# A change to a kernel

A Trainium2 kernel in raw Bass. Each change is traced through the code before it is run; then its result is given, and at the end why.

## The inputs

From the reference program:

~~~python
D_MODEL = 1024
BATCH = 1
SEQ = 1024
DEPTH = 1
HG_HEADS = 4
HG_DK = 128
HG_DV = 128
HG_WIDTH = HG_HEADS * HG_DK
HG_CHUNK = 64
DA_HEADS = 4
DA_HEAD = 64
DA_VDIM = 2 * DA_HEAD
DA_QK_WIDTH = DA_HEADS * 2 * DA_HEAD
DA_WIDTH = DA_HEADS * DA_VDIM
Q_BLOCK = 128
ROPE_THETA = 10000.0
N_GROUPS = 4
EXPERTS_PER_GROUP = 8
N_EXPERTS = N_GROUPS * EXPERTS_PER_GROUP
TOP_K = 2
D_FF_EXPERT = 512
MOE_BLOCK = 128
EPS = 1e-6
IN_COLS = 4 * HG_WIDTH + 2 * DA_QK_WIDTH + DA_WIDTH + 2 * D_MODEL
HEAD_DIM = 64
MIX_WIDTH = D_MODEL
A_HEADS = (MIX_WIDTH // 2) // HEAD_DIM
A_KV_HEADS = 2
A_GROUP = A_HEADS // A_KV_HEADS
B_HEADS = (MIX_WIDTH // 2) // HEAD_DIM
WINDOW = 128
BLOCK = 128
D_FF = 4 * D_MODEL
A_Q_W = A_HEADS * HEAD_DIM
A_KV_W = A_KV_HEADS * HEAD_DIM
B_W = B_HEADS * HEAD_DIM
IN_SPLITS = tuple(np.cumsum([A_Q_W, A_KV_W, A_KV_W, B_W, B_W, B_W]).tolist())
IN_WIDTH = A_Q_W + 2 * A_KV_W + 3 * B_W + B_HEADS
_drawn_inputs = setup_inputs
def setup_inputs(seed=0):
    out = dict(first_inputs(seed))
    for name, value in second_inputs(seed + 1).items():
        if name != "x":
            out[name + "_2"] = value
    return out
def setup_inputs(seed=0):
    import zlib
    import numpy as np
    out = dict(_drawn_inputs(seed))
    spreads = {}
    factors = {'hg_out_norm': 3.116,
     'b_router_group': 3.491,
     'attn_norm_g_2': 5.658,
     'q_norm_a_2': 8.0,
     'k_norm_a_2': 8.0,
     'sink_logits_2': 193.978,
     'q_norm_b_2': 8.0,
     'k_norm_b_2': 8.0,
     'mlp_norm_g_2': 3.506}
    for name, (base, spread) in spreads.items():
        noise = np.random.default_rng([zlib.crc32(name.encode()), seed]).standard_normal(out[name].shape)
        drawn = base * np.exp(spread * noise) if base else spread * noise
        out[name] = __import__('jax').numpy.asarray(drawn.astype(out[name].dtype))
    for name, factor in factors.items():
        out[name] = (out[name] * factor).astype(out[name].dtype)
    return out
~~~

## The kernel

This version passes the check below. Parts that the changes do not touch are left out, as marked.

~~~python
from contextlib import ExitStack
import math
import numpy as np
import concourse.bass as bass
import concourse.mybir as mybir
from concourse.alu_op_type import AluOpType as ALU
ACT = mybir.ActivationFunctionType
AX = mybir.AxisListType
F32, F32R, BF16, I32 = mybir.dt.float32, mybir.dt.float32r, mybir.dt.bfloat16, mybir.dt.int32
P = 128
S, D = 1024, 1024
NT, ND = S // P, D // P
N = 512
# ... lines 14 to 19 left out
NG, NE8, NE = 4, 8, 32
FF = 512
TOPK = 2
NBLK = (S * TOPK + NE * (P - 1)) // P
NBLK += NBLK % 2
NSLOT_BLK = NBLK + 2
NOWHERE = 4096
Y_LOW = 16
HD, AH, AKV, BH = 64, 8, 2, 8
# ... lines 29 to 31 left out
RING = 4
# ... lines 33 to 38 left out
    def then(ins):
        eng.wait_ge(sem, done(ins))
# ... lines 41 to 49 left out
        self.nc, self.base, self.n = nc, base, 0
    def at(self, name, kb, shape, dt=F32):
        self.n += 1
        return self.nc.alloc_sbuf_tensor_at(f"{name}_{self.n}", list(shape), dt, offset=self.base + (int(kb * KB) + 31) // 32 * 32)
RINGS, CONST, ACTS, FREE, XRES = 0, 24, 32, 96, 175
class Env:
    def __init__(self, nc, ctx, dram):
        self.nc, self.ctx, self.d, self.nsem = nc, ctx, dram, 0
        base = (nc.sbuf_base + 31) // 32 * 32
        ctx.enter_context(nc.sbuf_tensor("arena", [P, 207 * KB // 4], F32))
        self.mem = Mem(nc, base)
        self.pair = [ctx.enter_context(nc.psum_tensor(f"banks{i}", [P, 2 * N], F32)) for i in range(4)]
        self.bank = [self.pair[i // 2][:, i % 2 * N:i % 2 * N + N] for i in range(8)]
        at = self.mem.at
# ... lines 64 to 69 left out
        self.ident = at("ident", CONST, [P, P])
# ... lines 71 to 74 left out
    def sem(self, name):
        self.nsem += 1
        self.sems.append(self.nc.alloc_semaphore(name=f"{name}_{self.nsem}"))
        return self.sems[-1]
# ... lines 79 to 82 left out
def keep_clock(pe, v, bank, n):
    for _ in range(n):
        pe.matmul(v.bank[bank][:, 0:P], v.ident[:, :], v.ident[:, :], start=True, stop=True)
# ... lines 86 to 88 left out
class FirstColumns:
    BETWEEN = 3
    def __init__(self, v, w, cols, gain, raw_kb, hi_kb, lo_kb, gain_kb, small_kb, ready, free, link_name):
        at, sem = v.mem.at, v.sem
        self.v, self.w, self.gain, self.cols, self.ready, self.free = v, w, gain, cols, ready, free
        self.raw = [at(f"first_raw{i}", kb, [P, ND // 2, N]) for i, kb in enumerate(raw_kb)]
        self.hi, self.lo = at("first_hi", hi_kb, [P, ND, N], F32R), at("first_lo", lo_kb, [P, ND, N], F32R)
# ... lines 96 to 98 left out
        self.hi_done, self.lo_done = sem("first_hi_done"), sem("first_lo_done")
        self.rows_in = [sem(f"rows_in{t}") for t in range(NT)]
# ... lines 101 to 114 left out
    def low(self, dve, ks):
        for k in ks:
            dve.wait_ge(self.hi_done, k + 1)
            dve.tensor_tensor(self.lo[:, k, :], self.raw_of(k), self.hi[:, k, :].bitcast(F32), ALU.subtract).then_inc(self.lo_done, 1)
# ... lines 119 to 160 left out
    def multiply(self, pe, t):
        rows_ = slice(t * P, (t + 1) * P)
        hi, lo, out = self.v.act_hi, self.v.act_lo, self.v.bank[t % 2][:, :]
# ... lines 164 to 166 left out
        for k in range(ND):
            if t == 0:
                pe.wait_ge(self.lo_done, k + 1)
            pe.matmul(out, hi[:, k, rows_], self.hi[:, k, :], start=(k == 0), stop=False)
            pe.matmul(out, hi[:, k, rows_], self.lo[:, k, :], start=False, stop=False)
            mm = pe.matmul(out, lo[:, k, rows_], self.hi[:, k, :], start=False, stop=(k == ND - 1))
            if k == (self.BETWEEN if t else self.BETWEEN_FIRST) and t + 1 < NT:
# ... lines 174 to 186 stand in the diff
        self.copy = copy
        self.junk = v.mem.at("junk", FREE + 64, [P, D])
    def xs(self, t):
        return self.v.xres[:, t, :]
    def sync(self, sp):
        def rows_(t):
            sp.dma_start(self.v.xres[:, t, :], self.v.d["x"][t * P:(t + 1) * P, :]).then_inc(self.rows_in[t], 16)
# ... lines 194 to 221 left out
    def vector(self, dve):
        _, then = chain(dve, self.link)
# ... lines 224 to 228 left out
        for t in range(1, NT):
            if t + 1 < NT:
                self.norm(dve, then, t + 1, self.xs(t + 1))
            self.act_low(dve, t)
# ... lines 233 to 239 stand in the diff
                         v.sem("bank_ready"), v.sem("bank_free"), "block2_link")
        at = v.mem.at
# ... lines 242 to 259 stand in the diff
            act.wait_ge(self.squared, t)
# ... lines 261 to 263 left out
    def scalar(self, act):
# ... lines 265 to 267 left out
        for t in range(NT):
# ... lines 269 to 272 left out
            if t:
# ... lines 274 to 286 stand in the diff
            ins.then_inc(self.added, 1)
# ... lines 288 to 297 left out
    def __init__(self, kind, parts, cols, act, k, first, last, b0=0, rows_=(0, NT)):
        self.rows_ = rows_
        self.kind, self.parts, self.cols, self.act, self.k = kind, parts, cols, act, k
        self.first, self.last, self.b0 = first, last, b0
        self.after = None
        self.units = range(*rows_) if kind == "nat" else range(2 * (cols // P))
class Ring:
    def __init__(self, v, cols=N):
        self.v, self.cols = v, cols
        self.landed = [v.sem(f"w_landed{i}") for i in range(RING)]
        self.hi_done, self.lo_done = v.sem("w_hi_done"), v.sem("w_lo_done")
# ... lines 309 to 325 left out
class LastColumns:
    BETWEEN = 5
    def __init__(self, v, w, gain, act, raw_kb, hi_kb, lo_kb, gain_kb, junk_kb, xs_kb, start, free, freed, xs=4, junk_dt=F32):
        at, sem = v.mem.at, v.sem
# ... lines 330 to 332 left out
        self.hi, self.lo = at("last_hi", hi_kb, [P, ND, N], F32R), at("last_lo", lo_kb, [P, ND, N], F32R)
# ... lines 334 to 338 left out
        self.hi_done, self.lo_done = sem("last_hi_done"), sem("last_lo_done")
        self.out_done, self.added, self.squared = sem("last_out"), sem("last_added"), sem("last_squared")
        self.ms_done, self.rt_done, self.xs_done, self.turned = sem("ms_done"), sem("rt_done"), sem("xs_done"), sem("turned")
    def load(self, sp):
        for s, count in self.start:
# ... lines 344 to 352 left out
    def low(self, pool):
        for k in range(ND):
            pool.wait_ge(self.hi_done, k + 1)
            pool.tensor_tensor(self.lo[:, k, :], self.raw[:, k, :], self.hi[:, k, :].bitcast(F32), ALU.subtract).then_inc(self.lo_done, 1)
    def multiply(self, pe, t, between=None):
        hi, lo = self.act
# ... lines 359 to 449 left out
    nc, sem = v.nc, v.sem
    started = RING if ring else 0
    ring = ring or Ring(v)
    landed, hi_done, lo_done, used = ring.landed, ring.hi_done, ring.lo_done, sem("w_used")
# ... lines 454 to 459 left out
        def _(sp):
            def load(sp, i):
                if i >= RING:
                    sp.wait_ge(lo_done, i - RING + 1)
                for ap, c0, c1 in turns[i][0].parts:
                    sp.dma_start(v.w_raw[:, i % RING, c0:c1], ap).then_inc(landed[i % RING], 16)
            if head:
                head.sync(sp)
            if prelude:
                prelude.sync(sp)
            if sp_before:
                sp_before(sp)
            for i, (tile, units, n) in enumerate(turns):
                if i >= started:
                    load(sp, i)
                for f in sp_steps.get(n, ()):
                    f(sp)
            if tail:
                tail.sync(sp)
        count, arrived, spent, n_used, n_banks = [0] * RING, [], [], 0, NT if head else 0
# ... lines 480 to 509 left out
        def _(pool):
            def low(pool, i):
                cols = turns[i][0].cols
                pool.wait_ge(hi_done, i + 1)
                pool.tensor_tensor(v.w_lo[:, i % RING, :cols], v.w_raw[:, i % RING, :cols],
                                   v.w_hi[:, i % RING, :cols].bitcast(F32), ALU.subtract).then_inc(lo_done, 1)
            if head:
                head.gpsimd(pool)
            for i, (tile, units, n) in enumerate(turns):
                if i >= started:
                    low(pool, i)
                for f in pool_steps.get(n, ()):
                    pool.wait_ge(lo_done, n + 1)
                    f(pool)
            if pool_after:
                pool_after(pool)
            if tail:
                tail.gpsimd(pool)
        @block.vector
        def _(dve):
            if head:
                head.vector(dve)
            if prelude:
                prelude.vector(dve)
            dve_program(dve)
            if tail:
                tail.vector(dve)
# ... lines 537 to 587 left out
        at, sem = v.mem.at, v.sem
# ... lines 589 to 623 left out
    half = HD // 2
# ... lines 625 to 639 left out
    at = v.mem.at
# ... lines 641 to 652 left out
        at, sem = v.mem.at, v.sem
# ... lines 654 to 658 left out
        self.hi = [at(f"gate_hi{i}", RINGS + 8 + 4 * i, [P, ND, P], F32R) for i in range(2)]
        self.lo = [at(f"gate_lo{i}", RINGS + 16 + 4 * i, [P, ND, P], F32R) for i in range(2)]
        self.staged = at("gate_staged", CONST + 2, [P, 2, N])
        self.landed = [sem(f"gate_w_landed{i}") for i in range(2)]
        self.hi_done, self.lo_done = sem("gate_hi_done"), sem("gate_lo_done")
        self.ready, self.read = sem("gate_ready"), sem("gate_read")
# ... lines 665 to 689 left out
    def low(self, pool, b):
        pool.wait_ge(self.hi_done, b + 1)
        pool.tensor_tensor(self.lo_of(b), self.raw_of(b), self.hi_of(b).bitcast(F32), ALU.subtract).then_inc(self.lo_done, 1)
# ... lines 693 to 717 left out
        b, half = divmod(n, 2)
# ... lines 719 to 721 left out
    nc, at, sem, d = v.nc, v.mem.at, v.sem, v.d
# ... lines 723 to 728 left out
    index = {name: g for g, name in enumerate(order)}
# ... lines 730 to 756 left out
        for half in range(2):
# ... lines 758 to 796 left out
        done, then = chain(dve, link)
# ... lines 798 to 803 left out
        def norm(name, heads, gain, before, meanwhile=None):
# ... lines 805 to 841 left out
        at, sem = v.mem.at, v.sem
# ... lines 843 to 908 left out
    nc, at, sem, d = v.nc, v.mem.at, v.sem, v.d
# ... lines 910 to 924 left out
    v.hg_kept, v.rows_in = sem("hg_kept"), sem("qk_rows_in")
# ... lines 926 to 934 left out
        def _(sp):
            gates.load(sp, 1)
            for b in range(HG_BLOCKS):
                gates.load(sp, b + 2)
                if b == HG_BLOCKS - 2:
                    sp.dma_start(v.dq_rows[:, :], d["dq"][0:P, :]).then_inc(v.rows_in, 16)
                    sp.dma_start(v.dk_rows[:, :], d["dk"][0:P, :]).then_inc(v.rows_in, 16)
                for n in (2 * b, 2 * b + 1):
                    gates.store(sp, n)
# ... lines 944 to 1003 left out
        def _(pool):
            pool.memset(scT[:, :, :, :], 0.0).then_inc(zero, 1)
            gates.low(pool, 1)
            for h in range(HG_H):
                gates.low(pool, h + 2)
                pool.wait_ge(ops, 4 * h + 2)
                pool.dma_start(by_tile(v.hqT[:, h, :]), d["hog"][:, h * HG_D:(h + 1) * HG_D].rearrange("(t p) c -> p t c", p=P)).then_inc(hog_in[h], 16)
            gates.low(pool, 6)
            gates.low(pool, 7)
            gates.low(pool, 8)
            for h in range(HG_H):
                pool.wait_ge(normed, h + 1)
                pool.dma_start(d["o_hg"][:, h * HG_D:(h + 1) * HG_D].rearrange("(t p) c -> p t c", p=P), head(v.hv, h)).then_inc(v.hg_kept, 16)
# ... lines 1017 to 1152 left out
        mm = pe.matmul(pair[:, c], q_both, k_both[:, c], start=False, stop=(c.stop < nk))
    return pe.matmul(pair[:, nk - P:nk], v.ident_bf[:, :], v.mask_bf[:, :], start=False, stop=True)
def diff_attention_stage(v):
    nc, at, sem, d = v.nc, v.mem.at, v.sem, v.d
# ... lines 1157 to 1184 left out
    scored, maxed, exped, mixed = sem("scored"), sem("maxed"), sem("exped"), sem("mixed")
# ... lines 1186 to 1324 left out
        def _(pool):
            for i in range(2):
                for a in range(2):
                    pool.memset(q_lo[i][half_rows(1 - a), a, :, :].bitcast(F32), 0.0).then_inc(q_zero, 1)
                    pool.wait_ge(q_zero, 2 * i + a + 1)
            for b in range(HG_BLOCKS + 1, GATE_BLOCKS):
                gates.low(pool, b)
            ring.low_first(pool)
# ... lines 1333 to 1490 left out
    nc, sem = v.nc, v.sem
    order = order or [(t, h) for t in range(NT) for h in range(2)]
    turned, hi_done, lo_done = sem("turned"), sem("hi_done"), sem("lo_done")
    rows_in = [sem(f"turn_rows_in{t}") for t in range(NT)] if load else None
# ... lines 1495 to 1524 left out
    def tensor(pe):
        for n in range(2 * NT):
            t, h = order[n]
            if n >= 8:
                pe.wait_ge(lo_done, n - 7)
            if load and h == 0:
                pe.wait_ge(rows_in[t], 16)
            if scale and h == 1:
                pe.wait_ge(scaled, t + 1)
            for c in range(4):
                mm = pe.transpose(v.bank[n % 8][:, c * P:(c + 1) * P], chunk(t, 4 * h + c), v.ident[:, :])
            mm.then_inc(turned, 1)
# ... lines 1537 to 1542 left out
def branch_stage(v):
    nc, at, sem, d = v.nc, v.mem.at, v.sem, v.d
# ... lines 1545 to 1587 left out
        done, then = chain(dve, link)
# ... lines 1589 to 1611 left out
    lo_done = sem("mix_lo_done")
# ... lines 1613 to 1618 left out
    def low(dve, i):
        g, u = i // 4, i % 4
        dve.wait_ge(hi_done, i + 1)
        c, t = 2 * g + u % 2, slice(u // 2 * N, u // 2 * N + N)
        dve.tensor_tensor(v.mix_lo[:, c, t], m[:, i % 2, :], v.mix_hi[:, c, t].bitcast(F32), ALU.subtract).then_inc(lo_done, 1)
# ... lines 1624 to 1664 left out
def router_rows(v, last):
    at, sem, d = v.mem.at, v.sem, v.d
    XS = last.XS
    xT = at("xT", RINGS, [P, 2, ND, P])
# ... lines 1669 to 1675 stand in the diff
    v.table_in = sem("table_in")
    xT_done, logit, link = sem("xT_done"), sem("logit"), sem("dve_link")
    LOGITS, ALL = 6, NG + NE
    def sync(sp):
        last.load(sp)
        sp.dma_start(wr[:, :, 0:NG], d["w_router_group"].rearrange("(k p) n -> p k n", p=P)).then_inc(const_in, 16)
        sp.dma_start(wr[:, :, NG:], d["w_router_expert"].rearrange("(k p) n -> p k n", p=P)).then_inc(const_in, 16)
        sp.dma_start(bias[:, 0:NG], d["b_router_group"].broadcast_to([P, NG])).then_inc(const_in, 16)
        sp.dma_start(bias[:, NG:], d["b_router_expert"].broadcast_to([P, NE])).then_inc(const_in, 16)
        sp.dma_start(v.upper[:, :], d["upper"]).then_inc(v.table_in, 16)
        sp.dma_start(v.firsts[:, :], d["firsts"].broadcast_to([P, N_FIRST])).then_inc(v.table_in, 16)
        sp.dma_start(v.y_rows[:, :, :], d["y_rows"].rearrange("p (a n) -> p a n", a=2)).then_inc(v.table_in, 16)
        sp.wait_ge(last.lo_done, ND)
# ... lines 1689 to 1713 left out
        _, then = chain(dve, link)
# ... lines 1715 to 1726 left out
    def tensor(pe):
        def logits(t):
            pe.wait_ge(xT_done, 2 * t + 2)
            if t == 0:
                pe.wait_ge(const_in, 64)
                pe.wait_ge(last.free, last.freed + LOGITS + 1)
            for k in range(ND):
                mm = pe.matmul(v.bank[LOGITS][:, t * ALL:(t + 1) * ALL], xT[:, t % 2, k, :], wr[:, k, :], start=(k == 0), stop=(k == ND - 1))
            mm.then_inc(logit, 1)
        for t in range(NT):
            last.multiply(pe, t, (lambda: last.turn(pe, t - 1, xT_done)) if t else None)
            if t:
                logits(t - 1)
        keep_clock(pe, v, 7, 2)
        last.turn(pe, NT - 1, xT_done)
        keep_clock(pe, v, 7, 5)
# ... lines 1743 to 1749 stand in the diff
    v.w_landed = [sem(f"w_landed{r}") for r in range(EXPERT_TILES)]
    v.xg = [at(f"xg{i}", RINGS + 4 * i, [P, D]) for i in range(2)]
# ... lines 1752 to 1755 left out
    v.idx_set, v.idx_seen = sem("idx_set"), sem("idx_seen")
    v.g_exp, v.p_exp = at("g_exp", CONST + 4, [P, NT * NG]), at("p_exp", CONST + 4.25, [P, NT])
# ... lines 1758 to 1763 stand in the diff
    pool.sem_inc(v.idx_seen, 1)
def gather_rows(v, pool, p):
    pool.indirect_dma_start(v.xg[p][:, :], None, v.d["xn"], bass.IndirectOffsetOnAxis(ap=v.idx[p][:, 0:1], axis=0),
                            bounds_check=S - 1, oob_is_err=False).then_inc(v.x_in[p], 16)
def expert_high(v, act, c):
    act.wait_ge(v.w_landed[c], 16)
    act.activation(v.e_hi[c % EXPERT_SLOTS][:, :], v.w_raw_e[c][:, :], ACT.Copy).then_inc(v.e_hi_done, 1)
def scatter_rows(v, pool, rows_, p):
    pool.indirect_dma_start(v.d["y"], bass.IndirectOffsetOnAxis(ap=v.idx[2 + p][:, 1:2], axis=0), rows_, None,
                            bounds_check=TOPK * S - 1, oob_is_err=False).then_inc(v.y_out[p], 16)
def load_expert_tile(v, sp, e, c, kind):
    r, half = c % EXPERT_TILES, c % 2
    src = v.d[kind][bass.ds(e, 1), :, :].rearrange("o (p k) n -> p (o k n)", p=P)
    sp.dma_start(v.w_raw_e[r][:, :], src[:, half * EXPERT_COLS:(half + 1) * EXPERT_COLS]).then_inc(v.w_landed[r], 16)
def router_stage(v):
    nc, at, sem, d = v.nc, v.mem.at, v.sem, v.d
    f = FREE
    lg, firsts, upper, y_rows = v.lg, v.firsts, v.upper, v.y_rows
    ones = at("ones", f + 28.5, [P, P])
    hot_row = at("hot_row", f + 48, [P, TOPK * NT, P], BF16)
    hot_blk = at("hot_blk", f + 60, [P, TOPK * NT, NBLK])
    hot_y = at("hot_y", f + 64, [P, TOPK * NT, 2, NBLK], BF16)
# ... lines 1786 to 1792 stand in the diff
    B = [at(f"small{i}", f + 43 + 0.25 * i, [P, NT * NE8]) for i in range(12)]
    cmp_ = at("cmp", f + 67.5, [P, NE * (NT - 1)])
    cmp_blk = at("cmp_blk", f + 52, [1, (NSLOT_BLK - NE) * NE])
# ... lines 1796 to 1798 left out
    v.e_w = at("e_w", CONST + 2, [P, TOPK, NT])
    v.blk_e = at("blk_e", CONST + 2.5, [1, NSLOT_BLK], I32)
    v.turns = at("turns", CONST + 2.75, [1, 8], I32)
    v.slots = at("slots", CONST + 3, [P, NBLK, 2], I32)
    link = sem("dve_link")
    x_exp, exped, chosen, ranked, ones_set = sem("x_exp"), sem("exped"), sem("chosen"), sem("ranked"), sem("ones_set")
    hot_made, slotted, slots_set = sem("hot_made"), sem("slotted"), sem("slots_set")
    def first(a, n):
        return firsts[:, a:a + n]
    widths = (NG, NE8, NSLOT_BLK, NT, NBLK // 2, P, NBLK, NE, NE)
# ... lines 1809 to 1816 stand in the diff
            pool.wait_ge(v.xg_set, 4)
            for p in range(2):
                scatter_rows(v, pool, v.xg[p][:, :], p)
            for p in range(2):
                pool.wait_ge(v.y_out[p], 16)
            pool.wait_ge(slots_set, 2)
            for p in range(2):
                set_index(v, pool, p, v.slots[:, p, :], 1 + p)
                gather_rows(v, pool, p)
        @block.scalar
        def _(act):
            act.activation(v.g_sum[:, 0:1], v.ident[:, 0:1], ACT.Exp)
            expert_high(v, act, 0)
            act.wait_ge(x_exp, 1)
            act.activation(v.g_exp[:, :], B[0][:, 0:NT * NG], ACT.Exp).then_inc(exped, 1)
            act.wait_ge(x_exp, 2)
            act.activation(v.p_exp[:, :], B[10][:, 0:NT], ACT.Exp).then_inc(exped, 1)
            expert_high(v, act, 1)
        @block.vector
        def _(dve):
# ... lines 1837 to 1866 left out
            for k in range(TOPK):
                ins = dve.tensor_tensor(picks[:, k, :].rearrange(four, t=NT, g=NG), hot[k].unsqueeze(2).broadcast_to([P, NT, NG, NE8]), of_group, ALU.mult)
                (done if k < TOPK - 1 else then)(ins)
# ... lines 1870 to 1875 stand in the diff
            c3 = cmp_[:, :].rearrange("p (e n) -> p e n", n=NT - 1)
            then(dve.tensor_tensor(c3, count.unsqueeze(2).broadcast_to([P, NE, NT - 1]), f_tile[:, 1:].unsqueeze(1).broadcast_to([P, NE, NT - 1]),
# ... lines 1878 to 1895 left out
            every = [P, TOPK * NT, NBLK]
# ... lines 1897 to 1901 left out
            for i in range(TOPK):
                a = slice(i * NT, (i + 1) * NT)
                dve.tensor_tensor(hot_row[:, a, :], f_row.unsqueeze(1).broadcast_to(part), row_f[:, a].unsqueeze(2).broadcast_to(part),
                                  ALU.is_equal).then_inc(hot_made, 1)
            y_row, past = A[0][:, 0:NBLK], A[3][:, 0:NBLK]
# ... lines 1907 to 1910 left out
            dve.tensor_copy(v.slots[:, :, 1], y_row).then_inc(slots_set, 1)
            dve.tensor_tensor(v.slots[:, :, 0], y_row, past, ALU.add).then_inc(slots_set, 1)
            n_more = NSLOT_BLK - NE
            c3 = cmp_blk[:, :].rearrange("p (b e) -> p b e", e=NE)
            then(dve.tensor_tensor(c3, upto[0:1].unsqueeze(1).broadcast_to([1, n_more, NE]),
                                   f_block[0:1, 0:n_more].unsqueeze(2).broadcast_to([1, n_more, NE]), ALU.is_le))
            then(dve.tensor_reduce(A[7][0:1, 0:n_more], c3, AX.X, ALU.add))
# ... lines 1918 to 1926 stand in the diff
            pe.wait_ge(ones_set, 2)
            keep_clock(pe, v, 7, 26)
# ... lines 1929 to 1945 left out
def experts_stage(v):
    nc, at, sem, d = v.nc, v.mem.at, v.sem, v.d
    TILES, SLOTS, COLS = EXPERT_TILES, EXPERT_SLOTS, EXPERT_COLS
    KD, KF = D // P, FF // P
    first_sem = len(v.sems)
    head = v.block2_head = FirstOfBlock2(v)
# ... lines 1952 to 1954 left out
    hi = v.e_hi
    lo = [at(f"w_lo{s}", o + 8 * (SLOTS + s), [P, COLS], F32R) for s in range(SLOTS)]
    o += 16 * SLOTS
    hid = at("hid", o, [P, FF])
# ... lines 1959 to 1964 stand in the diff
    idx = v.idx
    b_x, b_h1, b_h3, b_hT, b_y = v.bank[0:2], v.bank[2], v.bank[3], v.bank[4], v.bank[6:8]
    landed = v.w_landed
    hi_done, lo_done, w_used = v.e_hi_done, sem("w_lo_done"), sem("w_used")
    x_in, y_out = v.x_in, v.y_out
    x_turned, x_hi, x_lo = (sem(n) for n in ("x_turned", "x_hi", "x_lo"))
    silu_done, hid_done, h_turned, hidT_hi, hidT_lo, y_read = (sem(n) for n in ("silu_done", "hid_done", "h_turned", "hidT_hi", "hidT_lo", "y_read"))
    y_seen, link = sem("y_seen"), sem("dve_link")
    PAIR = 2 * TILES
    def loops(eng):
        return eng.value_load(v.turns[0:1, 0:1], min_val=NE // 2 - 1, max_val=NBLK // 2 - 1)
    with nc.Block(no_gpsimd_drain=True) as block:
        @block.sync
        def _(sp):
            n_loops = loops(sp)
# ... lines 1980 to 1983 left out
            def block_loads(i, p, more):
# ... lines 1985 to 1990 left out
                for c in (8, 9):
                    sp.wait_ge(lo_done, PAIR * i + 6 * p + c - TILES + 1)
                    load(e, c, "w3")
                if more:
                    e = expert(bass.ds(b + 2, 1))
                    for c in (10, 11):
                        sp.wait_ge(lo_done, PAIR * i + 6 * p + c - TILES + 1)
# ... lines 1998 to 2001 left out
            block_loads(n_loops, 0, False)
            e = expert(bass.ds(2 * n_loops + 1, 1))
# ... lines 2004 to 2013 stand in the diff
            def index(j, slots, count):
                set_index(v, pool, j, slots, count)
            def gather(p):
# ... lines 2017 to 2022 stand in the diff
                    pool.wait_ge(x_turned, 2 * b + 2)
                    pool.wait_ge(x_in[p], 16 * i + 16)
# ... lines 2025 to 2043 stand in the diff
            def high(i, c):
                if c >= 5:
                    act.wait_ge(w_used, PAIR * i + c - SLOTS + 1)
                act.wait_ge(landed[c % TILES], 32 * i + 16 * (c // TILES) + 16)
                act.activation(hi[c % SLOTS][:, :], raw[c % TILES][:, :], ACT.Copy).then_inc(hi_done, 1)
            def x_high(p, count):
                for h in range(2):
                    act.wait_ge(x_turned, count + h + 1)
                    act.activation(xT[p][0][:, 4 * h:4 * h + 4, :], b_x[h].rearrange("p (k t) -> p k t", t=P), ACT.Copy).then_inc(x_hi, 1)
            def gate(n_used):
                act.wait_ge(w_used, n_used)
# ... lines 2055 to 2058 left out
            def y_copy(p, i, n_used):
                act.wait_ge(w_used, n_used)
                act.wait_ge(y_out[p], 16 * i + 16)
                for h in range(2):
                    act.activation(y[p][:, h * N:(h + 1) * N], b_y[h][:, :], ACT.Copy).then_inc(y_read, 1)
# ... lines 2064 to 2079 left out
            act.wait_ge(w_used, 1)
            act.wait_ge(landed[4], 16)
            act.activation(hi[0][:, :], raw[4][:, :], ACT.Copy).then_inc(hi_done, 1)
# ... lines 2083 to 2088 left out
            act.activation(warm[:, :], v.ident[:, 0:NT], ACT.Silu)
            plain_block(n_loops, 0, False)
            high(n_loops, 11)
# ... lines 2092 to 2098 stand in the diff
            def low(i, c):
                dve.wait_ge(hi_done, PAIR * i + c + 1)
                dve.tensor_tensor(lo[c % SLOTS][:, :], raw[c % TILES][:, :], hi[c % SLOTS][:, :].bitcast(F32), ALU.subtract).then_inc(lo_done, 1)
            def x_low(p, count):
                for h in range(2):
                    dve.wait_ge(x_hi, count + h + 1)
                    dve.tensor_tensor(xT[p][1][:, 4 * h:4 * h + 4, :], b_x[h].rearrange("p (k t) -> p k t", t=P),
                                      xT[p][0][:, 4 * h:4 * h + 4, :].bitcast(F32), ALU.subtract).then_inc(x_lo, 1)
            def times(b, n_used):
                dve.wait_ge(w_used, n_used)
# ... lines 2109 to 2126 left out
            dve.sem_inc(hid_done, 1)
            dve.sem_inc(y_read, 2)
            low(0, 0)
            n_loops = loops(dve)
            x_low(0, 0)
# ... lines 2132 to 2143 stand in the diff
            plain_block(n_loops, 0, False)
            b = 2 * n_loops + 1
# ... lines 2146 to 2153 stand in the diff
                pe.matmul(out, left[0], right[0], start=first, stop=False)
                pe.matmul(out, left[0], right[1], start=False, stop=False)
                return pe.matmul(out, left[1], right[0], start=False, stop=last)
# ... lines 2157 to 2162 left out
            def up(i, c, p, bank):
                half = c % 2
                pe.wait_ge(lo_done, PAIR * i + c + 1)
                for k in range(KD // 2):
                    cols, kk = slice(k * N, (k + 1) * N), half * KD // 2 + k
                    mm = three(bank[:, :], [x[:, kk, :] for x in xT[p]], [w[c % SLOTS][:, cols] for w in (hi, lo)], kk == 0, kk == KD - 1)
                mm.then_inc(w_used, 1)
# ... lines 2170 to 2175 left out
            def down(i, c):
                half = c % 2
                pe.wait_ge(lo_done, PAIR * i + c + 1)
                for k in range(KF // 2):
                    for h in range(D // N):
# ... lines 2181 to 2186 stand in the diff
                    pe.wait_ge(x_in[1 - p], 16 * i + 16 + 16 * p)
                    turn_x(1 - p)
# ... lines 2189 to 2201 left out
            n_loops = loops(pe)
# ... lines 2203 to 2217 left out
            turn_h(b)
            keep_clock(pe, v, 5, 9)
# ... lines 2220 to 2227 stand in the diff
def block2_tensors(v):
    at = v.mem.at
# ... lines 2230 to 2236 left out
    v.upto, v.ones_b = at("upto", o, [P, P]), at("ones_b", o + 0.5, [P, P])
# ... lines 2238 to 2243 left out
class AttentionOperands:
    SEQUENCE = [(0, 2), (0, 0), (0, 1), (1, 0), (1, 1), (1, 2)] + [(t, step) for t in range(2, NT) for step in range(3)]
    OF_ACT, OF_DVE = (2, 2, AKV + 1), (2, 2, 0)
    TOP, BOTTOM = slice(0, HD), slice(HD, 2 * HD)
    def __init__(self, v):
        at, sem = v.mem.at, v.sem
# ... lines 2250 to 2270 left out
        for b, bank in enumerate(banks):
# ... lines 2272 to 2292 left out
    def dve_part(self, dve, t, step, banks):
        for b, bank in enumerate(banks if step < 2 else ()):
            heads = slice(4 * b, 4 * b + 4)
            dve.wait_ge(self.prep_act, self.act_upto[t, step] - 1 + b)
            if step == 0:
                lo, hi = self.q_both[t % 2][self.BOTTOM, heads, :], self.q_hi[t % 2][self.TOP, heads, :]
            else:
                lo, hi = self.k_both[self.TOP, heads, self.tile(t)], self.k_hi[self.TOP, heads, self.tile(t)]
# ... lines 2301 to 2323 left out
    def columns(self, dve, done, then):
# ... lines 2325 to 2329 left out
        hi = c_hi[:, :, :].bitcast(F32)
# ... lines 2331 to 2340 left out
def project2_stage(v):
    nc, at, sem, d = v.nc, v.mem.at, v.sem, v.d
# ... lines 2343 to 2345 left out
    index = {name: g for g, name in enumerate(order)}
# ... lines 2347 to 2366 left out
    head = v.block2_head
# ... lines 2368 to 2444 left out
    head.copy = keep_qa
    def dve_program(dve):
        done, then = chain(dve, link)
# ... lines 2448 to 2465 left out
        then(dve.scalar_tensor_tensor(out=dif[:, :, :], in0=u[:, :, :], scalar=-1.0, in1=e[:, :, :], op0=ALU.add, op1=ALU.subtract))
# ... lines 2467 to 2533 left out
    nc, at, sem, d = v.nc, v.mem.at, v.sem, v.d
# ... lines 2535 to 2564 left out
        before = min(7, starts[t] - starts[t - 1])
# ... lines 2566 to 2569 left out
    scored, maxed, exped = sem("scored"), sem("maxed"), sem("exped")
# ... lines 2571 to 2576 left out
        def _(sp):
            sp.dma_start(alibi[1][:, :, :], d["alibi"][:, HALF:2 * HALF, :]).then_inc(alibi_in, 16)
# ... lines 2579 to 2609 left out
        def _(pool):
            for t in range(2, NT):
                pool.wait_ge(scored, starts[t - 1])
                for step in range(2):
                    ops.pool_part(pool, t, step)
# ... lines 2615 to 2751 left out
    sem, d = v.sem, v.d
# ... lines 2753 to 2769 left out
class Rounds:
    A, B, C = ("11", "S1", "S2", "S4", "S3", "12", "22"), ("11", "T1", "T2", "22", "T3", "21", "T4"), ("11", "22", "12", "12", "22", "11", "21")
    SUMMED_APART = (0, 1, 2, 4)
    PARTS, RING, PRODUCTS = 14, 3, 7
# ... lines 2774 to 2777 left out
        at, sem, d = v.mem.at, v.sem, v.d
# ... lines 2779 to 2790 left out
        self.copied, self.summed, self.joined = sem("copied"), sem("summed"), sem("joined")
        self.rectified, self.squared = sem("rectified"), sem("squared")
        self.slots = [{"11": 0, "12": 1, "22": 2, "21": 3}]
# ... lines 2794 to 2881 left out
        r, p, _ = self.of(q)
# ... lines 2883 to 2944 left out
    sem = v.sem
    made = sem("xT_made")
# ... lines 2947 to 2978 left out
        _, then = chain(dve, sem("dve_link"))
# ... lines 2980 to 2989 left out
    def tensor(pe):
        for t in range(NT):
            last.multiply(pe, t)
            if t:
                last.turn(pe, t - 1, made)
        w.first_part(pe, last.added)
        last.turn(pe, NT - 1, made)
# ... lines 2997 to 3004 left out
        at = 2 * p + 4 - (w.up(r) and p >= 5)
# ... lines 3006 to 3204 left out
    loaded, made = v.sem("constants"), v.sem("constants_bf")
    with nc.Block() as block:
        @block.sync
        def _(sp):
            sp.dma_start(v.ident[:, :], d["ident"]).then_inc(loaded, 16)
            sp.dma_start(v.mask_f[:, :], d["mask"]).then_inc(loaded, 16)
        @block.vector
        def _(dve):
            dve.wait_ge(loaded, 32)
            dve.tensor_copy(v.ident_bf[:, :], v.ident[:, :]).then_inc(made, 1)
            dve.tensor_copy(v.mask_bf[:, :], v.mask_f[:, :]).then_inc(made, 1)
# ... lines 3216 to 3239 left out
    half = DA_D // 2
# ... lines 3241 to 3249 left out
    y_row = (token[:, None, :] + S * np.arange(TOPK)[None, :, None]).reshape(P, TOPK * NT) - NOWHERE
# ... lines 3251 to 3287 left out
~~~

## The check

Each version is built for the chip and then run in the instruction-level simulator with its race detector on. The run must end, and the outputs must be finite and agree with the reference within bounds. A version can fail by a data race, a semaphore race, a deadlock, NaN or inf, wrong values, a read of memory that it has not written, or a refusal by the build. The simulator fills memory that was never written with NaN and refuses most reads of bytes that still belong to an earlier tile. The race detector takes semaphore waits and drains, with what follows from them, as order. Queue order serves between TensorE's matmuls and transposes, except in the row-tile case below; on another engine it does not order a compute instruction's write after an earlier compute instruction's read, whatever the distance. It also counts as data races, when nothing orders them, two engines on one PSUM bank and 32-partition quadrant, reads included; two matmuls from different row tiles of one tiling mode into one bank and quadrant; and two Pool instructions in which different Q7 cores both read or both write the same 16 partitions, the cores being counted from each operand's start partition. A wait on an engine's compute instruction covers its earlier compute instructions. Most reads of SBUF or PSUM bytes last written under another tensor's name are refused, padding included.

## Change 1, to the kernel above

~~~diff
--- before.py
+++ after.py
@@ -174,13 +174,13 @@
                 self.turn(pe, t + 1)
         mm.then_inc(self.ready, 1)
     def tensor(self, pe):
-        keep_clock(pe, self.v, 7, self.SPARE[0])
+        keep_clock(pe, self.v, self.JUNK, self.SPARE[0])
         self.turn(pe, 0)
-        keep_clock(pe, self.v, 7, self.SPARE[1])
+        keep_clock(pe, self.v, self.JUNK, self.SPARE[1])
         for t in range(NT):
             self.multiply(pe, t)
 class FirstOfInput(FirstColumns):
-    SPARE = (20, 10)
+    SPARE, JUNK = (20, 10), 7
     BETWEEN_FIRST = ND - 1
     def __init__(self, v, ready, free, copy):
         super().__init__(v, v.d["w_in"], COL["dq"], v.d["norm_mix"], (FREE, FREE + 8), FREE + 16, FREE + 32, FREE + 72, CONST + 7, ready, free, "input_link")
@@ -233,7 +233,7 @@
             self.take(dve, t - 1)
         self.take(dve, NT - 1)
 class FirstOfBlock2(FirstColumns):
-    SPARE = (38, 10)
+    SPARE, JUNK, SUMMED = (16, 10), 1, 2
     XS, SLOTS, BETWEEN_FIRST = 3, 3, FirstColumns.BETWEEN
     def __init__(self, v):
         super().__init__(v, v.d["w_in_2"], COL2["qa"], v.d["attn_norm_g_2"], (RINGS, FREE + 64), FREE + 16, FREE + 32, FREE + 72, CONST + 5.5,
@@ -242,18 +242,68 @@
         self.xs_ = at("xs", FREE + 48, [P, self.XS, D])
         self.y = [at(f"y_rows{i}", kb, [P, TOPK, D]) for i, kb in enumerate((RINGS + 8, RINGS + 16, FREE + 64))]
         self.added, self.second_in = v.sem("added"), v.sem("second_row_in")
+        self.share = at("share", FREE + 56, [P, self.SUMMED, TOPK, P])
+        self.picked, self.shareT = at("picked", FREE + 58, [P, 2 * self.SUMMED, P]), at("shareT", FREE + 76, [P, self.SUMMED, P])
+        self.made, self.share_turned, self.share_kept = v.sem("shares_made"), v.sem("share_turned"), v.sem("share_kept")
+        self.half_down, self.y_kept, self.summed, self.last_out = v.sem("half_down"), v.sem("y_kept"), v.sem("rows_summed"), v.sem("last_out")
     def xs(self, t):
         return self.xs_[:, t % self.XS, :]
+    def make_shares(self, dve, then):
+        v, f_row = self.v, self.v.firsts[:, ROW_AT:ROW_AT + P]
+        every = range(self.SUMMED)
+        for t in every:
+            for k in range(TOPK):
+                a = k * NT + t
+                ins = dve.scalar_tensor_tensor(out=self.picked[:, 2 * k + t, :], in0=f_row, scalar=v.row_f[:, a:a + 1],
+                                               in1=v.e_last[:, k, t:t + 1].broadcast_to([P, P]), op0=ALU.is_equal, op1=ALU.mult)
+        then(ins)
+        dve.tensor_tensor(self.picked[:, 0:2, :], self.picked[:, 0:2, :], self.picked[:, 2:4, :], ALU.add).then_inc(self.made, 1)
+        for t in every:
+            for k in range(TOPK):
+                ins = dve.tensor_scalar(self.share[:, t, k, :], v.ident[:, :], v.e_w[:, k, t:t + 1], None, ALU.mult)
+        ins.then_inc(self.made, 1)
+    def turn_shares(self, pe):
+        pe.wait_ge(self.made, 1)
+        for t in range(self.SUMMED):
+            mm = pe.transpose(self.v.bank[5][:, t * P:(t + 1) * P], self.picked[:, t, :], self.v.ident[:, :])
+        mm.then_inc(self.share_turned, 1)
+    def keep_shares(self, act):
+        act.wait_ge(self.share_turned, 1)
+        act.activation(self.shareT[:, :, :], self.v.bank[5][:, 0:2 * P].rearrange("p (a t) -> p a t", t=P), ACT.Copy).then_inc(self.share_kept, 1)
+    def sum_rows(self, pe, t):
+        if t == 0:
+            pe.wait_ge(self.made, 2)
+            pe.wait_ge(self.share_kept, 1)
+            pe.wait_ge(self.second_in, 16)
+        pe.wait_ge(self.rows_in[t], 16)
+        for k in range(TOPK):
+            for h in range(2):
+                pe.matmul(self.v.bank[4 + 2 * t + h][:, :], self.share[:, t, k, :], self.y_row(t, k)[:, h * N:(h + 1) * N], start=(k == 0), stop=False)
+    def sum_last(self, pe, t):
+        for h in range(2):
+            mm = pe.matmul(self.v.bank[4 + 2 * t + h][:, :], self.shareT[:, t, :], self.y_last[:, h * N:(h + 1) * N], start=False, stop=True)
+        mm.then_inc(self.summed, 1)
+    def tensor(self, pe):
+        pe.wait_ge(self.y_kept, 2)
+        self.sum_last(pe, 0)
+        self.sum_rows(pe, 1)
+        self.sum_last(pe, 1)
+        super().tensor(pe)
+    def load_rows(self, sp, t):
+        rows_of = self.v.d["y"].rearrange("(k t p) c -> t p k c", p=P, t=NT)
+        if t == 0:
+            for k in range(TOPK):
+                sp.dma_start(self.y_row(0, k), rows_of[0, :, k, :]).then_inc((self.rows_in[0], self.second_in)[k], 16)
+        else:
+            sp.dma_start(self.y[t % self.SLOTS][:, :, :], rows_of[t, :, 0:TOPK, :]).then_inc(self.rows_in[t], 16)
     def y_row(self, t, k):
         return self.y[t % self.SLOTS][:, k, :]
     def sync(self, sp):
-        rows_of = self.v.d["y"].rearrange("(k t p) c -> t p k c", p=P, t=NT)
-        for k in range(TOPK):
-            sp.dma_start(self.y_row(0, k), rows_of[0, :, k, :]).then_inc((self.rows_in[0], self.second_in)[k], 16)
-        for t in range(1, NT):
+        sp.wait_ge(self.last_out, 16)
+        for t in range(self.SUMMED, NT):
             if t >= self.SLOTS:
                 sp.wait_ge(self.added, t - self.SLOTS + 1)
-            sp.dma_start(self.y[t % self.SLOTS][:, :, :], rows_of[t, :, 0:TOPK, :]).then_inc(self.rows_in[t], 16)
+            self.load_rows(sp, t)
     def square(self, act, t):
         act.wait_ge(self.added, t + 1)
         if t:
@@ -274,13 +324,27 @@
                 self.take(act, t - 1)
         self.take(act, NT - 1)
     def gpsimd(self, pool):
-        pass
+        pool.wait_ge(self.y_kept, 2)
+        pool.wait_ge(self.second_in, 16)
+        for t in range(self.SUMMED):
+            pool.wait_ge(self.rows_in[t], 16)
+        pool.indirect_dma_start(self.v.d["y"], bass.IndirectOffsetOnAxis(ap=self.v.idx[3][:, 1:2], axis=0), self.y_last[:, :], None,
+                                bounds_check=TOPK * S - 1, oob_is_err=False).then_inc(self.last_out, 16)
     def vector(self, dve):
         _, then = chain(dve, self.link)
         def add(t):
             x = self.v.xres[:, t, :]
+            if t < self.SUMMED:
+                dve.wait_ge(self.summed, t + 1)
+                for h in range(2):
+                    c = slice(h * N, h * N + N)
+                    ins = dve.tensor_tensor(x[:, c], self.v.bank[4 + 2 * t + h][:, :], x[:, c], ALU.add)
+                    if h == 0:
+                        then(ins)
+                ins.then_inc(self.added, 1)
+                return
             for k in range(TOPK):
-                dve.wait_ge(self.second_in if t == 0 and k else self.rows_in[t], 16)
+                dve.wait_ge(self.rows_in[t], 16)
                 ins = dve.scalar_tensor_tensor(out=x, in0=self.y_row(t, k), scalar=self.v.e_w[:, k, t:t + 1], in1=x, op0=ALU.mult, op1=ALU.add)
                 if k == 0:
                     then(ins)
@@ -1669,7 +1733,7 @@
     wr = at("w_router", FREE + 72, [P, ND, NG + NE])
     bias = at("b_router", FREE + 73.25, [P, NG + NE])
     lg = v.lg = at("logits", FREE + 73.5, [P, NT, NG + NE])
-    v.firsts = at("firsts", FREE + 74.75, [P, N_FIRST])
+    v.firsts = at("firsts", FREE + 77.5, [P, N_FIRST])
     v.upper, v.y_rows = at("upper", FREE + 76.25, [P, P]), at("y_rows", FREE + 76.75, [P, 2, TOPK * NT])
     expert_memory(v)
     const_in, stored = sem("const_in"), [sem(f"xn_stored{i}") for i in range(XS)]
@@ -1743,7 +1807,8 @@
         logits(NT - 1)
     return Tail(sync, scalar, gpsimd, vector, tensor)
 EXPERT_TILES, EXPERT_COLS, EXPERT_SLOTS = 6, 4 * N, 4
-N_FIRST = NG + NE8 + NSLOT_BLK + NT + NBLK // 2 + P + NBLK + 2 * NE
+ROW_AT = NG + NE8 + NSLOT_BLK + NT + NBLK // 2
+N_FIRST = ROW_AT + P + NBLK + 2 * NE
 def expert_memory(v):
     at, sem = v.mem.at, v.sem
     v.w_raw_e = [at(f"w_raw{r}", ACTS + 8 * r, [P, EXPERT_COLS]) for r in range(EXPERT_TILES)]
@@ -1758,6 +1823,8 @@
     v.g_sum, v.p_sum = at("g_sum", CONST + 4.5, [P, NT]), at("p_sum", CONST + 4.75, [P, NT])
     v.idx = [at(f"idx{i}", CONST + 6 + 0.125 * i, [P, 2], I32) for i in range(4)]
     v.y_out = [sem(f"y_out{i}") for i in range(2)]
+    v.nil, v.nil_set, v.y_cleared = at("nil", FREE + 68, [P, D]), sem("nil_set"), sem("y_cleared")
+    v.e_last = at("e_last", CONST + 2.25, [P, TOPK, NT])
 def set_index(v, pool, j, slots, count):
     pool.tensor_copy(v.idx[j][:, :], slots).then_inc(v.idx_set, 1)
     pool.wait_ge(v.idx_set, count)
@@ -1786,7 +1853,7 @@
     dest = at("dest", f + 29.125, [P, TOPK * NT])
     dest_i = at("dest_i", f + 29.25, [P, TOPK * NT], I32)
     row_i = at("row_i", f + 29.375, [P, TOPK * NT], I32)
-    row_f = at("row_f", f + 29.5, [P, TOPK * NT])
+    row_f = v.row_f = at("row_f", CONST + 2.125, [P, TOPK * NT])
     base = at("base", f + 29.625, [P, TOPK * NT])
     ss, ms, rt, tmp = (at(f"r{i}", f + 30 + 0.125 * i, [P, NT]) for i in range(4))
     A = [at(f"route{i}", f + 31 + i, [P, NT * NE]) for i in range(12)]
@@ -1809,8 +1876,16 @@
     f_group, f_expert, f_block, f_tile, f_turn, f_row, f_base, f_own, f_more = (
         first(a, n) for a, n in zip(np.cumsum((0,) + widths[:-1]).tolist(), widths))
     with nc.Block(no_gpsimd_drain=True) as block:
+        @block.sync
+        def _(sp):
+            sp.wait_ge(v.nil_set, 1)
+            for k in range(TOPK):
+                for t in range(FirstOfBlock2.SUMMED):
+                    a = k * S + t * P
+                    sp.dma_start(d["y"][a:a + P, :], v.nil[:, :]).then_inc(v.y_cleared, 16)
         @block.gpsimd
         def _(pool):
+            pool.memset(v.nil[:, :], 0.0).then_inc(v.nil_set, 1)
             for p in range(2):
                 pool.memset(v.xg[p][:, :], 0.0).then_inc(v.xg_set, 1)
                 pool.memset(v.idx[2 + p][:, :], NOWHERE).then_inc(v.xg_set, 1)
@@ -1870,6 +1945,13 @@
             dve.tensor_tensor(taken[:, :], picks[:, 0, :], picks[:, 1, :], ALU.add).then_inc(chosen, 1)
             dve.tensor_tensor(grid(B[0], NG), G, g_top.unsqueeze(2).broadcast_to([P, NT, NG]), ALU.subtract).then_inc(x_exp, 1)
             dve.tensor_tensor(B[10][:, 0:NT], ms[:, :], ss[:, :], ALU.subtract).then_inc(x_exp, 1)
+            dve.wait_ge(exped, 2)
+            then(dve.tensor_reduce(v.g_sum[:, :], v.g_exp[:, :].rearrange("p (t n) -> p t n", n=NG), AX.X, ALU.add))
+            then(dve.reciprocal(v.g_sum[:, :], v.g_sum[:, :]))
+            then(dve.tensor_scalar(v.p_sum[:, :], v.p_exp[:, :], 1.0, None, ALU.add))
+            then(dve.reciprocal(v.p_sum[:, :], v.p_sum[:, :]))
+            then(dve.tensor_tensor(v.e_w[:, 0, :], v.p_sum[:, :], v.g_sum[:, :], ALU.mult))
+            then(dve.tensor_tensor(v.e_w[:, 1, :], v.e_w[:, 0, :], v.p_exp[:, :], ALU.mult))
             dve.wait_ge(ranked, 1)
             count, more, upto = A[4][:, 0:NE], A[5][:, 0:NE], A[6][:, 0:NE]
             then(dve.tensor_copy(count, v.bank[1][:, 0:NE]))
@@ -1918,9 +2000,13 @@
             then(dve.tensor_copy(v.blk_e[:, 0:NE], f_block[0:1, 0:NE]))
             then(dve.tensor_scalar(v.blk_e[:, NE:], A[7][0:1, 0:n_more], float(NE - 1), None, ALU.min))
             n_pairs = (NBLK - NE) // 2
-            then(dve.tensor_scalar(A[8][0:1, 0:n_pairs], f_turn[0:1, 0:n_pairs], upto[0:1, NE - 1:NE], None, ALU.is_lt))
-            then(dve.tensor_reduce(A[9][0:1, 0:1], A[8][0:1, 0:n_pairs], AX.X, ALU.add))
+            then(dve.tensor_scalar(A[8][:, 0:n_pairs], f_turn[:, 0:n_pairs], upto[:, NE - 1:NE], None, ALU.is_lt))
+            then(dve.tensor_reduce(A[9][:, 0:1], A[8][:, 0:n_pairs], AX.X, ALU.add))
             then(dve.tensor_scalar(v.turns[:, 0:1], A[9][0:1, 0:1], float(NE // 2 - 1), None, ALU.add))
+            last_base = A[9][:, 1:2]
+            then(dve.tensor_scalar(last_base, A[9][:, 0:1], float(2 * P), float(P * (NE - 1)), ALU.mult, ALU.add))
+            then(dve.scalar_tensor_tensor(out=v.e_last[:, :, :], in0=base[:, :].rearrange("p (k t) -> p k t", t=NT), scalar=last_base,
+                                          in1=v.e_w[:, :, :], op0=ALU.is_equal, op1=ALU.mult))
         @block.tensor
         def _(pe):
             pe.wait_ge(v.table_in, 48)
@@ -1959,6 +2045,7 @@
     silu = at("silu", o + 2, [P, FF])
     hidT = [at(f"hidT{i}", o + 4 + 2 * i, [P, KF, P], F32R) for i in range(2)]
     y = [at(f"y{i}", o + 8 + 4 * i, [P, D]) for i in range(2)]
+    head.y_last = y[1]
     xg = v.xg
     xT = [[at(f"xT{i}{j}", RINGS + 8 + 8 * i + 4 * j, [P, KD, P], F32R) for j in range(2)] for i in range(2)]
     warm = at("warm", CONST + 5.75, [P, 8])
@@ -2004,10 +2091,16 @@
             for c in (10, 11):
                 sp.wait_ge(lo_done, PAIR * n_loops + c - TILES + 1)
                 load(e, c, "w2")
+            sp.wait_ge(v.y_cleared, 32 * FirstOfBlock2.SUMMED)
             head.load_half(sp, 1)
             head.load_gain(sp)
             sp.wait_ge(x_turned, 4 * n_loops + 4)
             head.load_half(sp, 0)
+            sp.wait_ge(w_used, PAIR * n_loops + 10)
+            for p in range(2):
+                sp.wait_ge(y_out[p], 16 * n_loops + 32 - 16 * p)
+            head.load_rows(sp, 0)
+            head.load_rows(sp, 1)
         @block.gpsimd
         def _(pool):
             n_loops = loops(pool)
@@ -2017,6 +2110,10 @@
                 gather_rows(v, pool, p)
             def scatter(p):
                 scatter_rows(v, pool, y[p][:, :], p)
+            def row_index(i, p, count):
+                pool.wait_ge(y_out[p], 16 * i + 16)
+                pool.sem_inc(y_seen, 1)
+                index(2 + p, v.slots[:, bass.ds(2 * i + p, 1), :].rearrange("p o c -> p (o c)"), count)
             def block_rows(i, p, more, count):
                 b = 2 * i + p
                 if more:
@@ -2025,19 +2122,17 @@
                     index(p, v.slots[:, bass.ds(b + 2, 1), :].rearrange("p o c -> p (o c)"), count)
                     gather(p)
                     count = count + 1
-                pool.wait_ge(y_out[p], 16 * i + 16)
-                pool.sem_inc(y_seen, 1)
-                index(2 + p, v.slots[:, bass.ds(b, 1), :].rearrange("p o c -> p (o c)"), count)
+                row_index(i, p, count)
                 pool.wait_ge(y_read, 2 * b + 4)
                 pool.sem_inc(y_seen, 1)
                 scatter(p)
+            pool.wait_ge(v.y_cleared, 32 * FirstOfBlock2.SUMMED)
             with pool.Fori(0, n_loops) as i:
                 for p in range(2):
                     block_rows(i, p, True, 4 * i + 2 * p + 3)
-            for p in range(2):
-                block_rows(n_loops, p, False, 4 * n_loops + p + 3)
-            for p in range(2):
-                pool.wait_ge(y_out[p], 16 * n_loops + 32)
+            block_rows(n_loops, 0, False, 4 * n_loops + 3)
+            row_index(n_loops, 1, 4 * n_loops + 4)
+            pool.wait_ge(y_out[0], 16 * n_loops + 32)
         @block.scalar
         def _(act):
             n_loops = loops(act)
@@ -2092,7 +2187,11 @@
             h_high(2 * n_loops + 1)
             act.wait_ge(w_used, PAIR * n_loops + 10)
             head.high(act, range(ND))
-            y_copy(1, n_loops, PAIR * n_loops + 12)
+            head.keep_shares(act)
+            act.wait_ge(y_out[1], 16 * n_loops + 16)
+            for h in range(2):
+                act.wait_ge(*((head.half_down, 1) if h == 0 else (w_used, PAIR * n_loops + 12)))
+                act.activation(head.y_last[:, h * N:(h + 1) * N], b_y[h][:, :], ACT.Copy).then_inc(head.y_kept, 1)
         @block.vector
         def _(dve):
             _, then = chain(dve, link)
@@ -2132,12 +2231,6 @@
             for c in range(1, 5):
                 low(0, c)
             x_low(1, 2)
-            then(dve.tensor_reduce(v.g_sum[:, :], v.g_exp[:, :].rearrange("p (t n) -> p t n", n=NG), AX.X, ALU.add))
-            then(dve.reciprocal(v.g_sum[:, :], v.g_sum[:, :]))
-            then(dve.tensor_scalar(v.p_sum[:, :], v.p_exp[:, :], 1.0, None, ALU.add))
-            then(dve.reciprocal(v.p_sum[:, :], v.p_sum[:, :]))
-            then(dve.tensor_tensor(v.e_w[:, 0, :], v.p_sum[:, :], v.g_sum[:, :], ALU.mult))
-            then(dve.tensor_tensor(v.e_w[:, 1, :], v.e_w[:, 0, :], v.p_exp[:, :], ALU.mult))
             with dve.Fori(0, n_loops) as i:
                 for p in range(2):
                     plain_block(i, p, True)
@@ -2146,8 +2239,12 @@
             times(b, PAIR * n_loops + 10)
             low(n_loops, 11)
             h_low(b)
+            dve.wait_ge(y_out[0], 16 * n_loops + 32)
+            head.make_shares(dve, then)
+            dve.wait_ge(w_used, PAIR * n_loops + 11)
+            head.low(dve, range(ND // 2))
             dve.wait_ge(w_used, PAIR * n_loops + 12)
-            head.low(dve, range(ND))
+            head.low(dve, range(ND // 2, ND))
         @block.tensor
         def _(pe):
             def three(out, left, right, first, last):
@@ -2181,6 +2278,14 @@
                         cols, kk = slice(k * D + h * N, k * D + (h + 1) * N), half * KF // 2 + k
                         mm = three(b_y[h][:, :], [x[:, kk, :] for x in hidT], [w[c % SLOTS][:, cols] for w in (hi, lo)], kk == 0, kk == KF - 1)
                 mm.then_inc(w_used, 1)
+            def down_by_halves(i, c):
+                half = c % 2
+                pe.wait_ge(lo_done, PAIR * i + c + 1)
+                for h in range(D // N):
+                    for k in range(KF // 2):
+                        cols, kk = slice(k * D + h * N, k * D + (h + 1) * N), half * KF // 2 + k
+                        mm = three(b_y[h][:, :], [x[:, kk, :] for x in hidT], [w[c % SLOTS][:, cols] for w in (hi, lo)], kk == 0, kk == KF - 1)
+                    mm.then_inc(w_used if h else head.half_down, 1)
             def plain_block(i, p, turn):
                 b, c = 2 * i + p, 6 * p
                 if turn:
@@ -2220,8 +2325,9 @@
             pe.wait_ge(hidT_lo, b + 1)
             pe.wait_ge(y_read, 2 * b + 2)
             down(n_loops, 10)
-            down(n_loops, 11)
-            keep_clock(pe, v, 5, 18)
+            head.turn_shares(pe)
+            down_by_halves(n_loops, 11)
+            head.sum_rows(pe, 0)
 QA_W, KVA_W, B_W = AH * HD, 2 * AKV * HD, BH * HD
 COL2 = dict(zip(("qa", "kva", "qb", "kb", "vb", "f"), np.cumsum([0, QA_W, KVA_W, B_W, B_W, B_W]).tolist()))
 KVF_W = KVA_W + BH
~~~

### Trace

1. The diff, hunk by hunk.
- `FirstColumns.tensor`: the clock-keeping bank becomes `JUNK`, 7 for the input, 1 for block 2.
- `FirstOfBlock2`: new `share` (FREE+56), `picked` (FREE+58), `shareT` (FREE+76), seven semaphores, and PE methods on banks 4 to 7.
- `sync`, `gpsimd`, `vector` of the head: rows from t=2 on are loaded after `last_out`; the last scatter moves here; tiles 0 and 1 are added from PSUM.
- `firsts` moves to FREE+77.5; `ROW_AT` names an offset.
- `expert_memory`: `nil` at FREE+68, `nil_set`, `y_cleared`, `e_last` at CONST+2.25.
- `router_stage`: `row_f` moves to CONST+2.125; a sync program writes zeros from `nil` to `y`; Pool fills `nil`; `e_w` is computed here; `e_last` is added.
- `experts_stage`: new waits, early row loads, halves of the last `down`, and shares.

2. PSUM first. `turn_shares` writes columns 0 to 255 of bank 5; ACT copies them and raises `share_kept`. `sum_rows(0)` writes banks 4 and 5 after `pe.wait_ge(self.share_kept, 1)`. Is bank 4 (`b_hT`) still being read? DVE raises `made` to 2 after `h_low(b)`, and a wait covers that engine's earlier instructions; ACT's `share_kept` follows `h_high`. `sum_rows(1)` takes banks 6 and 7 after `y_kept` reaches 2, which are ACT's reads of those banks. In `down_by_halves`, ACT reads bank 6 after `half_down` while PE writes bank 7: different banks. `start=(k == 0)` is the first matmul in each bank's group, and the Trainium skill's page on PSUM says such a matmul clears the bits of its own bank only, so the four groups keep their sums.

3. Head memory. With `hid` at FREE+48 (if `o` starts at 80 KiB, a line left out), `y[0]` would be FREE+56 to 60, the same bytes as `share` (2 KiB) and `picked` (4*128*4 = 2 KiB). Its scatter would have to be finished: `dve.wait_ge(y_out[0], 16 * n_loops + 32)` precedes `make_shares`. `xs_` slot 2 also covers FREE+56 to 60. Its first write follows tile 2's add, and DVE has waited for `summed` = 2 before that, which covers all PE reads of `share`.

4. `picked` indices are 2k+t: 0, 2, 1, 3 over the loop. `then(ins)` waits for the last, which covers the earlier ones, before the add over 0:2 and 2:4. Sums land in 0 and 1, which the two transposes read after `made` = 1.

5. Row loads. `y_row(0, k)` is at RINGS+8 and `y_row(1, k)` at RINGS+16, over `xT`. The wait `w_used, PAIR * n_loops + 10` comes after the last block's four `up` tiles, 4, 5, 8 and 9. DRAM `y` rows are read once both earlier scatters have completed, by the `y_out` waits of +32 and +16. The last scatter waits for those loads through `second_in` and `rows_in[0..1]`; later loads wait `last_out` 16. That chain is ordered.

6. `firsts`: N_FIRST = 4+8+50+8+24+128+48+64 = 334, or 1336 bytes, from FREE+77.5 to about FREE+78.81, below XRES = FREE+79. `e_last` needs 64 bytes at CONST+2.25, `row_f` 64 at CONST+2.125; `e_w` ends at CONST+2.0625. These fit. `staged` at CONST+2 belongs to an earlier stage, and the new tensors are written in the router first.

7. `nil` is [P, 1024] fp32, 4096 bytes, from FREE+68 to FREE+72. Who else uses those bytes? `raw[1]` of the head is at FREE+64 to 72; its load follows `sp.wait_ge(v.y_cleared, 32 * FirstOfBlock2.SUMMED)` = 64, and four DMAs of 16 give 64. That use closes.

8. What of the router's own temporaries? NBLK = (2048 + 4064) // 128 = 47, rounded to 48. `hot_blk` takes 16*48*4 = 3072 bytes, FREE+60 to 63. `hot_y` takes 16*2*48*2 = 3072 bytes, FREE+64 to 67. Both are clear of `nil`. Next, `cmp_ = at("cmp", f + 67.5, [P, NE * (NT - 1)])` with `f = FREE`: 32*7 = 224 elements, 896 bytes. In bytes past FREE it runs from 69120 to 70016. `nil` starts at 68*1024 = 69632. The two share 384 bytes of every partition, the first 96 columns of `nil`. The diff does not move `cmp_`.

9. Does an order save that overlap? Pool fills `nil` and raises `nil_set`; SP waits for it and issues four DMAs that read all of `nil`. DVE writes `c3`, a view of `cmp_`, after `dve.wait_ge(ranked, 1)`. DVE would have to wait for `y_cleared` or something following it. The printed waiters on `y_cleared` are SP and Pool in `experts_stage`, a later block; the diff adds none to the router's DVE. Lines 1837 to 1866 and 1878 to 1895 are left out but unchanged, and `y_cleared` is a new name, so they cannot wait on it. The DMA completion is therefore unordered with the DVE write: a write after a read with no edge between them.

10. Would the values betray it sooner? The DMAs may well finish before `ranked`, leaving zeros correct in `y`. If one were late, it would read bytes written under the name `cmp` or store comparison values. Either depends on timing; the missing order does not. The Pool memset against DVE's `cmp_` write has no printed edge settled here, and is not needed.

11. The remaining places. `e_w` now waits `exped` 2, which ACT raises after both inputs exist; `base` is read for `e_last` on DVE after the chain's waits. The Pool wait on `y_cleared` before the loop rests only on SP's DMAs, so it cannot lock. `JUNK` bank 1 belongs to the same PE that later multiplies there, and `x_low` has read it long before. The NOWHERE scatters have their rows out of bounds.

12. Weighed: the risky chains in the experts stage close by their waits. The 384-byte overlap of `nil` and `cmp_` is unordered on every schedule, and it lies in the router stage, ahead of the new sums. The forecast is a data race there, between the clearing DMA's read and the Vector engine's write of `cmp_`; a refused read or wrong values would need an unlucky timing.

Verdict before the run: it fails with a data race (chance of passing: 6 in 100).

### Result

The version read memory that it had not written, or went out of bounds.

~~~text
RuntimeError: Attempt to read data for sbuf tensor nil_141_6815 (id: 147) accessed memory that's potentially conflicting with
  - cmp_180_8936 (line 53, 
~~~

## Trying a fix

Step 8 found it: the clearing DMA reads `nil` from FREE+68, where `cmp_` wrote 384 bytes; the message's line 53 is the allocator's. `cmp_` needs 896 bytes of its own. The old `firsts` place, FREE+74.75 to 76.05, was vacated by the change and holds them.

~~~diff
--- before.py
+++ after.py
@@ -1859,5 +1859,5 @@
     A = [at(f"route{i}", f + 31 + i, [P, NT * NE]) for i in range(12)]
     B = [at(f"small{i}", f + 43 + 0.25 * i, [P, NT * NE8]) for i in range(12)]
-    cmp_ = at("cmp", f + 67.5, [P, NE * (NT - 1)])
+    cmp_ = at("cmp", f + 74.75, [P, NE * (NT - 1)])
     cmp_blk = at("cmp_blk", f + 52, [1, (NSLOT_BLK - NE) * NE])
     picks = at("picks", f + 32, [P, TOPK, NT * NE])
~~~

`cmp_` now ends at FREE+75.625, below `upper` at FREE+76.25 and above `lg`, which ends at FREE+74.625. Until the change `firsts` held these bytes through the router, so a left-out tensor there is unlikely. `nil` then keeps its zeros until the four DMAs finish. What weighs against it is a left-out temporary inside FREE+68 to 72, or a hidden fault in the new sums of the experts stage, whose printed waits close. Chance of passing: 84 in 100.

The patched version passed the check.

The pass confirms that the overlap was what stopped the run, and that nothing else fails behind it; no chip ran the patched version. The patch cures the fault by place: `cmp_` takes bytes that the change vacated, no wait is added, and every part of the change stays. The forecast's "unlikely" for a tensor at the new place rested partly on left-out lines.

## Why change 1 failed

The check refuses most reads of bytes last written under another tensor's name, this one included, and counts an unordered pair as a data race, so with a shared byte either DVE's write had to follow the clearing DMAs' completion, or Pool's memset of `nil` had to follow the last use of `cmp_`, or the places had to differ. Before the change there was no `nil` and no clearing DMA, so `cmp_` at `f + 67.5` needed neither.

A chip could be harmed on the same timing. Comparison values would go to rows of `y`. Earlier scatters overwrite most of them, but a row that only the last scatter writes is read by `sum_rows` before that scatter, so there they would be weighted into the result (not run).

The trace in hindsight. Steps 7 to 9 found the right pair and the right 384 bytes, and that nothing orders them. The false steps are 9, which calls the pair "a write after a read" although in the run a read came after the write, and 12, which forecasts a data race and says a refused read "would need an unlucky timing". Step 10 rightly says that a late DMA "would read bytes written under the name `cmp`", but the forecast leaned on its remark that the DMAs "may well finish before `ranked`". No time was estimated.

The printed code shows four DMAs of 128*4096 = 524288 bytes each, issued only after Pool's memset of `nil`. The Trainium skill's DMA page fits about 2 µs plus bytes/436e3 per DMA, measured on the gpsimd path; SP's DMAs take the hardware path, so this is only a rough guide. That is about 1.2 µs of data each, 4.8 µs for four, on top of the fixed cost. DVE's routing runs beside all this. A read after `c3` was therefore a live case, though left-out lines keep the exact time of `ranked` unknown.

The trace named no second fault. Step 5's "That chain is ordered" was not put to the test by the failing run, which stopped on `nil`; the patched version keeps those waits as they were and passes.

To carry over. When a change places a new buffer among fixed-offset temporaries, add up the bytes of each neighbour, and where two overlap without order, expect a failure on either timing: a read that comes after the other write may be refused by name, as here, or reported as a race, and a read that comes before it is still a race. An estimate of which comes first helps to tell the two apart.
